# A change to a kernel

A Trainium2 kernel in raw Bass. Each change is traced through the code before it is run; then its result is given, and at the end why.

## The inputs

From the reference program:

~~~python
D_MODEL = 2048
BATCH = 1
SEQ = 512
DEPTH = 2
D_MIX = D_MODEL
N_GROUPS = 4
GROUP_W = D_MIX // N_GROUPS
ROPE_THETA = 500000.0
NORM_EPS = 1e-6
Q_BLOCK = 128
RW_HEAD = 64
RW_HEADS = GROUP_W // RW_HEAD
RW_DECAY_LORA = 32
RW_A_LORA = 32
RW_V_LORA = 32
RW_GN_EPS = 64e-5
RW_COLS = 3 * GROUP_W + RW_DECAY_LORA + RW_A_LORA
ML_HEADS = 4
ML_HEAD = GROUP_W // ML_HEADS
ML_CONV = 4
ML_CHUNK = 64
ML_COLS = 4 * GROUP_W + 2 * ML_HEADS
MLA_HEADS = 4
MLA_V = GROUP_W // MLA_HEADS
MLA_NOPE = 128
MLA_ROPE = 64
MLA_QK = MLA_NOPE + MLA_ROPE
MLA_Q_LORA = 384
MLA_KV_LORA = 256
MLA_COLS = MLA_Q_LORA + MLA_KV_LORA + MLA_ROPE
DA_HEADS = 4
DA_V = GROUP_W // DA_HEADS
DA_QK = DA_V // 2
DA_ROT = DA_QK // 4
DA_COLS = 3 * GROUP_W
IN_WIDTHS = (D_MIX, RW_COLS, ML_COLS, MLA_COLS, DA_COLS)
N_IN = sum(IN_WIDTHS)
kernel_name = 'hybrid_rwkv7_mlstm_mla_diffattn_parallel_heads'
~~~

The reference program's inputs, by name, type and shape:

~~~text
x: float32 [1, 512, 2048]
norm_g: float32 [2, 2048]
w_in: float32 [2, 2048, 7944]
w_out: float32 [2, 2048, 2048]
branch_beta: float32 [2, 4]
rw_mu: float32 [2, 1600]
rw_w0: float32 [2, 512]
rw_w_up: float32 [2, 32, 512]
rw_a0: float32 [2, 512]
rw_a_up: float32 [2, 32, 512]
rw_v0: float32 [1, 512]
rw_v_dn: float32 [1, 512, 32]
rw_v_up: float32 [1, 32, 512]
rw_k_k: float32 [2, 512]
rw_k_a: float32 [2, 512]
rw_r_k: float32 [2, 8, 64]
rw_ln_w: float32 [2, 512]
rw_ln_b: float32 [2, 512]
ml_conv_w: float32 [2, 4, 1024]
ml_conv_b: float32 [2, 1024]
ml_i_b: float32 [2, 4]
ml_f_b: float32 [2, 4]
ml_norm_g: float32 [2, 512]
mla_q_norm_g: float32 [2, 384]
mla_kv_norm_g: float32 [2, 256]
mla_w_q_b: float32 [2, 384, 768]
mla_w_kv_b: float32 [2, 256, 1024]
mla_q_g: float32 [2, 192]
mla_k_g: float32 [2, 192]
da_q_g: float32 [2, 64]
da_k_g: float32 [2, 64]
da_lq1: float32 [2, 64]
da_lk1: float32 [2, 64]
da_lq2: float32 [2, 64]
da_lk2: float32 [2, 64]
da_sub_g: float32 [2, 128]
~~~

## The kernel

This version passes the check below. Parts that the changes do not touch are left out, as marked.

~~~python
from contextlib import ExitStack
import math
import numpy as np
import concourse.bass as bass
from concourse import mybir
BF16 = mybir.dt.bfloat16
F32 = mybir.dt.float32
F32R = mybir.dt.float32r
ALU = mybir.AluOpType
ACT = mybir.ActivationFunctionType
AX = mybir.AxisListType.X
P = 128
D, T, DEPTH = 2048, 512, 2
NT = T // P
KT = D // P
G = 512
EPS = 1e-6
GN_EPS = 64e-5
HEADS = 4
RW_CHUNK = 64
NCH = T // RW_CHUNK
LEVELS = (2, 4, 8, 16, 32)
MASKED = -1e30
Z0 = 0
RW0 = D
RW_COLS = 3 * G + 64
# ... lines 27 to 29 left out
N_IN = DA0 + 3 * G
LANE = 32
PIECES = (
# ... lines 33 to 44 left out
NG = len(PIECES)
TOKEN_MAJOR = (G_MLV, G_DAV)
KV1, KPE_LORA, GATES = (4 * G_MISC + j for j in range(3))
STEPS = NG * KT
EARLY_K = 12
OUT_PARTS = ((0, EARLY_K), (EARLY_K, KT))
OUT = [(4 * q + c, c, k, k == k0, k == k1 - 1) for q, (k0, k1) in enumerate(OUT_PARTS) for c in range(4) for k in range(k0, k1)]
TAIL = 4 * (len(OUT_PARTS) - 1)
TAIL_K = KT - EARLY_K
EARLY = sum(q < TAIL for q, *_ in OUT)
ALL_STEPS = STEPS + len(OUT)
HI_FIRST, HI_LAST = 2 * KT, STEPS + EARLY + 4
N_RAW, N_SPLIT = 6, 4
SPLIT_AHEAD = STEPS + EARLY + 2
LOADED_AHEAD = SPLIT_AHEAD + N_RAW
Y_LOADS = STEPS - KT + 3 + N_RAW + N_SPLIT
def tiles_of(g):
    return 3 if g == G_MISC else 4
ROWS_OF_MEAN = (slice(0, 3), slice(3, 4))
PROJ_TILES = [(n, m) for n in range(STEPS) for m in range(tiles_of(n // KT))]
OUT_TILES = [(n, m) for n in range(STEPS, STEPS + EARLY) for m in range(4)]
FILL = dict(
# ... lines 67 to 83 left out
N_PAR = _at
CONST = {}
_at = 0
for _name, _n in (("ident", P), ("ones", P), ("bones", P), ("eps", 2),
                  ("mask_b", P), ("mask_k", P), ("levels", 5 * 64), ("level1", 64), ("reset", T),
                  ("eye64", 64),
                  ("neg", P), ("rot_mla", 64), ("cos_mla", T), ("sin_mla", T),
                  ("cos_da", T), ("sin_da", T),
                  ("causal", P), ("sel_u", 4 * P), ("sel_f", 4 * P), ("sel_u4", 4)):
    CONST[_name] = (_at, _n)
    _at += _n
N_CONST = _at
ALWAYS = CONST["mask_b"][0]
RW_CONST = (ALWAYS, CONST["neg"][0])
LA_CONST = (CONST["rot_mla"][0], CONST["cos_da"][0])
DA_CONST = (CONST["cos_da"][0], CONST["causal"][0])
ML_CONST = (CONST["causal"][0], N_CONST)
SWAPPED = np.concatenate([np.arange(8, 16), np.arange(0, 8), np.arange(16, 64)])
def constants():
    c = np.zeros((P, N_CONST), np.float32)
    def put(name, a):
        c[:a.shape[0], CONST[name][0]:CONST[name][0] + a.shape[1]] = a
    r, q = np.arange(P)[:, None], np.arange(P)[None, :]
    put("ident", np.eye(P))
    put("ones", np.ones((P, P)))
    same = r // 64 == q // 64
    put("bones", same * 1.0)
    put("eps", np.tile(np.array([[EPS, GN_EPS]]), (P, 1)))
# ... lines 112 to 118 left out
    put("reset", np.tile((np.arange(T) % RW_CHUNK != 0) * 1.0, (P, 1)))
# ... lines 120 to 122 left out
    def tables(rot):
        inv = theta ** (-np.arange(0, rot, 2, dtype=np.float32) / np.float32(rot))
        ang = np.arange(T, dtype=np.float32)[:, None] * inv[None, :]
        return np.cos(ang).T.astype(np.float32), np.sin(ang).T.astype(np.float32)
# ... lines 127 to 129 left out
    def rotation(n, half, block):
        m = np.zeros((n, n), np.float32)
        for b in range(0, n, block):
            for j in range(half):
                m[b + half + j, b + j] = -1.0
                m[b + j, b + half + j] = 1.0
        return m
    put("rot_mla", np.concatenate([rotation(64, 32, 64)] * 2))
    cs, sn = tables(16)
    cd, sd = np.ones((P, T), np.float32), np.zeros((P, T), np.float32)
    for b in (0, 64):
        cd[b:b + 16], sd[b:b + 16] = np.concatenate([cs, cs]), np.concatenate([-sn, sn])
    put("cos_da", cd)
    put("sin_da", sd)
    put("causal", (r <= q) * 1.0)
    su, sf, s4 = np.zeros((36, 4 * P)), np.zeros((100, 4 * P)), np.zeros((36, 4))
    for h in range(HEADS):
        su[h, h * P:(h + 1) * P], su[32 + h, h * P:(h + 1) * P] = 1.0, -1.0
        sf[64 + h, h * P:(h + 1) * P] = 1.0
        s4[h, h], s4[32 + h, h] = 1.0, -1.0
    put("sel_u", su)
    put("sel_f", sf)
    put("sel_u4", s4)
    return c
def parameters(given):
    table = np.zeros((P, DEPTH, N_PAR + 4), np.float32)
    def put(name, layer, values, at=0):
        first = COLS[name]
        table[at:at + values.shape[1], layer, first:first + values.shape[0]] = values.T
    for layer in range(DEPTH):
        for name in ("rw_w0", "rw_a0", "rw_k_k", "rw_k_a", "rw_ln_w", "rw_ln_b", "rw_r_k", "ml_conv_w", "ml_conv_b",
                     "ml_norm_g", "mla_q_norm_g", "mla_kv_norm_g", "da_sub_g", "norm_g"):
            put(name, layer, given[name][layer].reshape(-1, P))
        put("rw_v0", layer, given["rw_v0"][0].reshape(-1, P))
        put("rw_mu", layer, given["rw_mu"][layer, :3 * G].reshape(-1, P))
        table[0:64, layer, COLS["rw_mu"] + 12] = given["rw_mu"][layer, 3 * G:]
        for name in ("mla_q_g", "mla_k_g"):
            table[:, layer, COLS[name]] = given[name][layer, :P]
            for at in (0, 64):
                table[at:at + 64, layer, COLS[name] + 1] = given[name][layer, P:]
        for name in ("da_q_g", "da_k_g"):
            for half in range(2):
                put(name, layer, given[name][layer:layer + 1], 64 * half)
                put(name + "_swapped", layer, given[name][layer:layer + 1, SWAPPED], 64 * half)
        for at, name in ((0, "ml_i_b"), (32, "ml_f_b")):
            put("gate_bias", layer, given[name][layer:layer + 1], at)
        for j, name in enumerate(("da_lq1", "da_lk1", "da_lq2", "da_lk2")):
            table[0:64, layer, COLS["lambdas"] + j] = given[name][layer]
        table[:, layer, N_PAR:] = given["branch_beta"][layer]
    return table
def planned():
    left, plan = PROJ_TILES + OUT_TILES, {}
    def place(name, h=0, j=0, through=None):
        if through is None:
            n = FILL[name][h] if isinstance(FILL[name], tuple) else FILL[name]
        else:
            n = sum(step < (through + 1) * KT for step, _ in left)
        plan[name, h, j] = left[:n]
        del left[:n]
        assert name[:3] == "da_" or all(step < STEPS for step, _ in plan[name, h, j]), name
# ... lines 190 to 242 left out
PLAN = planned()
def tiles_before(g):
    return 4 * g - (g > G_MISC)
def out_end(q):
    return STEPS + sum(r <= q for r, *_ in OUT)
def z_tile(tile):
    return 4 * (G_Z_RW, G_Z_ML, G_Z_LA, G_Z_DA)[tile // 4] + tile % 4
def build(nc, a, out):
    with ExitStack() as ctx:
        def sb(name, shape, dt=F32):
            return ctx.enter_context(nc.sbuf_tensor(name, shape, dt))
        def sem(name):
            return ctx.enter_context(nc.semaphore(name))
# ... lines 256 to 268 left out
        ARENA = 24528
        arena = sb("arena", [P, ARENA])
        def carve(at, *shape):
            n = int(np.prod(shape))
            assert at + n <= ARENA, (at, n)
            v = arena[:, at:at + n]
            if len(shape) == 2:
                v = v.rearrange("p (a b) -> p a b", a=shape[0])
            if len(shape) == 3:
                v = v.rearrange("p (a b c) -> p a b c", a=shape[0], b=shape[1])
            return v
        class Region:
            def __init__(self, at=0):
                self.at = at
            def __call__(self, *shape):
                v = carve(self.at, *shape)
                self.at += int(np.prod(shape))
                return v
        def const(name, region=None, first=0):
            at, n = CONST[name]
            return (always if region is None else region)[:, at - first:at - first + n]
        ps_proj = ctx.enter_context(nc.psum_tensor("ps_proj", [P, 4, 512], F32))
        ps = ctx.enter_context(nc.psum_tensor("ps", [P, 4, 512], F32))
        p_dram = nc.dram_tensor("projected", (4 * NG, P, T), F32, kind="Internal").ap()
        y_hi_dram = nc.dram_tensor("gated_hi", (EARLY_K, P, T), F32, kind="Internal").ap()
        y_lo_dram = nc.dram_tensor("gated_lo", (EARLY_K, P, T), F32, kind="Internal").ap()
        x_dram = out[0].rearrange("(i p) d -> p i d", p=P)
        ident, ones, bones = const("ident"), const("ones"), const("bones")
        eps_col, gn_eps_col = const("eps")[:, 0:1], const("eps")[:, 1:2]
        x_tok = carve(ARENA - NT * D, NT, D)
        def col(name, j=0):
            return par[:, COLS[name] + j:COLS[name] + j + 1]
        beta = par[:, N_PAR:N_PAR + 4]
# ... lines 302 to 316 left out
        rg = Region()
# ... lines 318 to 352 left out
        rg = Region()
# ... lines 354 to 376 left out
        rg = Region()
# ... lines 378 to 395 left out
        assert rg.at <= ARENA - NT * D, rg.at
        rg = Region()
        above_rw = Region(ml_early)
        ml_const = above_rw(ML_CONST[1] - ML_CONST[0])
        ml_lanes = above_rw(2, T)
        ml_gt, ml_sg = ml_lanes[:, 0, :], ml_lanes[:, 1, :]
        ml_in = rg(2, T + 3)
        ml_acc = rg(2, T)
        ml_sil = rg(2, T)
        ml_v = rg(NT, G)
        ml_ucol = rg(NT, 4)
        ml_m, ml_nf = rg(T), rg(T)
        ml_w = rg(NT, T)
        ml_s = rg(NT, T)
        ml_h, ml_den, ml_sq = rg(T), rg(T), rg(T)
        ml_o, ml_oe, ml_rs = rg(T), rg(T), rg(T)
        ml_z, ml_yo, ml_e = rg(T), rg(T), rg(T)
        assert rg.at <= ml_early, rg.at
        causal = const("causal", ml_const, ML_CONST[0])
        sel_u, sel_f = const("sel_u", ml_const, ML_CONST[0]), const("sel_f", ml_const, ML_CONST[0])
        sel_u4 = const("sel_u4", ml_const, ML_CONST[0])
        carry = ones[:, 0:1].to_broadcast([P, T])
        s_setup, s_masks_ready = sem("setup_loaded"), sem("masks_ready")
        s_params_loaded = sem("params_loaded")
        s_x_loaded = [sem(f"x_loaded_{i}") for i in range(NT)]
        s_hi_split = sem("hi_split")
# ... lines 422 to 513 left out
        s_ml_gate_cleared = sem("ml_gate_cleared")
        s_ml_gate_loaded = sem("ml_gate_loaded")
        s_ml_cleared = sem("ml_cleared")
        s_ml_ucol_mm = sem("ml_ucol_mm")
# ... lines 518 to 521 left out
        s_ml_conv = sem("ml_conv")
        s_ml_conv_tanh = sem("ml_conv_tanh")
        s_ml_qk_ready = sem("ml_qk_ready")
        s_ml_gate_abs = sem("ml_gate_abs")
        s_ml_gate_log = sem("ml_gate_log")
        s_ml_gates = sem("ml_gates")
        s_ml_u_mm = sem("ml_u_mm")
        s_ml_max = sem("ml_max")
        s_ml_w_exp = sem("ml_w_exp")
        s_ml_scores_mm = sem("ml_scores_mm")
        s_ml_s_ready = sem("ml_s_ready")
        s_ml_num_mm = sem("ml_num_mm")
        s_ml_h_sq = sem("ml_h_sq")
# ... lines 535 to 558 left out
        def steps_of_weights():
            for g, pieces in enumerate(PIECES):
                for k in range(KT):
                    yield "w_in", k, pieces
            for _, c, k, *_ in OUT:
                yield "w_out", k, [(c * G, G)]
# ... lines 565 to 570 left out
        for layer in range(DEPTH + 1):
# ... lines 572 to 579 left out
            with nc.Block() as block:
# ... lines 581 to 628 left out
                def _(pe):
# ... lines 630 to 659 left out
                    def out_product(n, i, bank):
                        _, _, k, first, last_k = OUT[n - STEPS]
                        w1, w2 = w_hi[:, n % N_SPLIT, :], w_lo[:, n % N_SPLIT, :]
                        y1, y2 = h_hi[:, k, i * P:(i + 1) * P], h_lo[:, k, i * P:(i + 1) * P]
                        for j, (lhsT, rhs) in enumerate(((y1, w1), (y1, w2), (y2, w1))):
                            last = mm(bank[:, i, :], lhsT, rhs, start=(first and j == 0),
                                      stop=(last_k and j == 2))
                        if i == 3:
                            last.then_inc(s_split_used, 1)
                        elif last_k:
                            last.then_inc(s_out_done, 1)
                    def out_early(n, i):
                        q, c, k, first, _ = OUT[n - STEPS]
                        if i == 0:
                            pe.wait_ge(s_raw_split, base + n + 1)
                            if c == 0:
                                pe.wait_ge(s_y_loaded[k // 3], 32)
                        if first:
                            if q:
                                pe.wait_ge(s_out_added, tail * 16 + 4 * (q - 1) + i + 1)
                            elif i == 0:
                                pe.wait_ge(s_proj_copied, tiles_before(NG))
                        out_product(n, i, ps_proj)
                    def fill(name, h=0, j=0):
                        for n, m in PLAN[name, h, j]:
                            (project if n < STEPS else out_early)(n, m)
# ... lines 686 to 747 left out
                    def turn_probs(n, probs, pt, v, h, name):
                        for j in range(NT):
                            for i in range(j, NT):
                                last = turn(ps[:, j, i * P:(i + 1) * P], probs[:, i, j * P:(j + 1) * P], ident)
                        last.then_inc(s_probs_turned, 1)
                        fill(name, h)
                        pe.wait_ge(s_probs_t_copied, NT * (n + 1))
                        for j in range(NT):
                            last = mm(ps[:, 0, j * P:T], v[:, j, h * P:(h + 1) * P], pt[:, j, j * P:T],
                                      start=(j == 0), stop=(j == NT - 1))
                        last.then_inc(s_pv_done, 1)
# ... lines 759 to 971 left out
                        if hp == 0:
                            fill("to_z_rw")
                        fill("rw_gate", hp)
                    fill("to_mlo")
                    fill("ml_first")
                    pe.wait_ge(s_y_ready, 8)
                    pe.wait_ge(s_ml_gate_loaded, 16 * 4)
                    for i in range(NT):
                        last = mm(ps[:, 3, 4 * i:4 * i + 4], ml_gt[0:36, i * P:(i + 1) * P], sel_u4[0:36, :],
                                  start=True, stop=True)
                    last.then_inc(s_ml_ucol_mm, 1)
                    pe.wait_ge(s_ml_ucol_ready, 1)
                    for h in range(HEADS):
                        if h:
                            pe.wait_ge(s_y_ready, 8 + h)
                        mm(ps[:, 0, :], sel_u[0:36, h * P:(h + 1) * P], ml_gt[0:36, :], start=True, stop=True)
                        mm(ps[:, 1, :], sel_f[64:100, h * P:(h + 1) * P], ml_gt[64:100, :], start=True, stop=True
                           ).then_inc(s_ml_u_mm, 1)
                        fill("ml_qk", h)
                        pe.wait_ge(s_ml_max, h + 1)
                        pe.wait_ge(s_ml_qk_ready, h + 1)
                        for i in range(NT):
                            last = mm(ps[:, i, i * P:T], ml_acc[:, 1, i * P:(i + 1) * P], ml_acc[:, 0, i * P:T],
                                      start=True, stop=True)
                        last.then_inc(s_ml_scores_mm, 1)
# ... lines 997 to 1054 left out
                def _(act):
                    counts = [0]
                    def link(ins):
                        counts[0] += 1
                        ins.then_inc(s_act_order, 1)
                        act.wait_ge(s_act_order, counts[0])
# ... lines 1061 to 1074 left out
                    def high_part(at_all):
                        act.wait_ge(s_raw_loaded[at_all % N_RAW], raw_target[at_all])
                        if at_all >= N_SPLIT:
                            act.wait_ge(s_split_used, at_all - N_SPLIT + 1)
                        width = widths[at_all]
                        nc.scalar.activation(w_hi[:, at_all % N_SPLIT, 0:width], raw[:, at_all % N_RAW, 0:width], ACT.Copy
                                             ).then_inc(s_hi_by_act, 1)
                    def fill(name, h=0, j=0):
                        for n, m in PLAN[name, h, j]:
                            if n < STEPS and n % KT == KT - 1:
                                evacuate(n // KT, m)
                            if m == tiles_of(n // KT if n < STEPS else 0) - 1 and n + N_SPLIT < HI_FIRST:
                                high_part(base + n + N_SPLIT)
                    def wait_stored(g):
                        for m in range(4):
                            act.wait_ge(s_stored[m], 16 * (g + 1 - (m == 3 and g >= G_MISC)))
                    def load_z(tile, z):
                        act.dma_start(z, p_dram[z_tile(tile)]).then_inc(s_z_loaded, 16)
                    def tanh_z(n, z, e):
                        act.wait_ge(s_z_loaded, 16 * (n + 1))
                        if n % 4 and n < EARLY_K:
                            act.wait_ge(s_y_kept, 32 * n)
                        nc.scalar.activation(e, z, ACT.Tanh, scale=0.5).then_inc(s_z_tanh, 1)
                    def keep_y(n, tile, yo, z, e):
                        act.wait_ge(s_y_ready, n + 1)
                        if n % 4 < 3:
                            load_z(tile + 1, z)
                        act.wait_ge(s_y_halves, n + 1)
                        act.dma_start(y_hi_dram[tile], e).then_inc(s_y_kept, 16)
                        act.dma_start(y_lo_dram[tile], yo).then_inc(s_y_kept, 16)
                    def rstd(dst, src, n, eps):
                        link(nc.scalar.activation(dst, src, ACT.Ln, scale=1.0 / n, bias=eps))
                        return nc.scalar.activation(dst, dst, ACT.Exp, scale=-0.5)
                    if not tail:
                        act.dma_start(always[:], a["const"][:, 0:ALWAYS]).then_inc(s_setup, 16)
                        act.dma_start(neg_f32, a["const"][:, CONST["neg"][0]:CONST["neg"][0] + P]).then_inc(s_setup, 16)
                        act.dma_start(par_all[:], a["params"]).then_inc(s_params_loaded, 16)
                    squares = [0]
                    def square_x(i, c, n):
                        squares[0] += 1
                        nc.scalar.activation(x_junk[:, 0:n], x_tok[:, i, c * n:(c + 1) * n], ACT.Square,
                                             accum_out=ms_parts[:, i, c:c + 1]).then_inc(s_x_squared, 1)
                        act.wait_ge(s_x_squared, squares[0])
                    def root_of_mean(n, tiles):
                        act.wait_ge(s_x_squares, n + 1)
                        nc.scalar.activation(rs_x[:, tiles], ms[:, tiles], ACT.Sqrt, scale=1.0 / D, bias=EPS).then_inc(s_x_mean, 1)
                    def copy_mean(n, tiles):
                        cols = slice(tiles.start * P, tiles.stop * P)
                        act.wait_ge(s_rs_mm, n + 1)
                        nc.scalar.activation(rs_b[:, cols], ps_proj[:, n, cols], ACT.Copy).then_inc(s_rs_ready, 1)
                    def keep_x(c, tiles=slice(0, NT)):
                        act.wait_ge(s_out_added, 4 * c + tiles.stop)
                        act.dma_start(x_dram[:, tiles, c * G:(c + 1) * G], x_tok[:, tiles, c * G:(c + 1) * G]
                                      ).then_inc(s_out_kept, 16)
# ... lines 1129 to 1166 left out
                    for k in range(KT):
# ... lines 1168 to 1173 left out
                        if k > 3:
                            fill("begin", 0, k)
                    act.dma_start(la_const, a["const"][:, LA_CONST[0]:LA_CONST[1]]).then_inc(s_la_loaded, 16)
                    for k in range(3):
                        by_head = a["mla_w_q_b"][layer, k * P:(k + 1) * P, :].rearrange("p (h c) -> p h c", h=HEADS)
                        act.dma_start(la_wq[:, k, :].rearrange("p (h c) -> p h c", h=HEADS), by_head[:, :, 0:P]).then_inc(s_la_loaded, 16)
                        act.dma_start(la_wq_pe[:, k, :].rearrange("p (h c) -> p h c", h=HEADS), by_head[:, :, P:192]).then_inc(s_la_loaded, 16)
                    act.dma_start(la_wkv, a["mla_w_kv_b"][layer].rearrange("(k p) n -> p k n", p=P)).then_inc(s_la_loaded, 16)
                    fill("to_misc")
# ... lines 1183 to 1190 left out
                    link(nc.scalar.activation(la_rs[:, 1, :], ps[:, 1, :], ACT.Ln, scale=1.0 / 256, bias=EPS))
                    nc.scalar.activation(la_rs, la_rs, ACT.Exp, scale=-0.5).then_inc(s_la_rs_ready, 1)
                    act.wait_ge(s_da_lam_mm, 1)
                    nc.scalar.activation(lam2, ps[:, 3, 0:2], ACT.Exp).then_inc(s_da_lam_exp, 1)
                    fill("la_sums")
                    if tail:
# ... lines 1197 to 1201 left out
                    def copy_turned(n, pt, name):
                        act.wait_ge(s_probs_turned, n + 1)
                        for j in range(NT):
                            nc.scalar.activation(pt[:, j, j * P:T], ps[:, j, j * P:T], ACT.Copy).then_inc(s_probs_t_copied, 1)
                        fill(name, n % HEADS)
                    for h in range(HEADS):
# ... lines 1208 to 1219 left out
                        link(nc.scalar.activation(la_rq, ps[:, 3, 0:NT], ACT.Ln, scale=1.0 / 192, bias=EPS))
                        nc.scalar.activation(la_rskq, la_rskq, ACT.Exp, scale=-0.5).then_inc(s_la_rs_ready, 1)
                        fill("la_qk", h)
                        act.wait_ge(s_row_max, h + 1)
                        for i in range(NT):
                            nc.scalar.activation(la_p[:, i, 0:(i + 1) * P], ps[:, i, 0:(i + 1) * P], ACT.Exp, scale=la_rq[:, i:i + 1], bias=la_mx[:, i:i + 1], accum_out=la_sum[:, i:i + 1]).then_inc(s_probs_exp, 1)
                        fill("la_probs", h)
                        if h:
# ... lines 1228 to 1236 left out
                    act.wait_ge(s_y_kept, 32 * 4)
                    act.dma_start(rw_const, a["const"][:, RW_CONST[0]:RW_CONST[1]]).then_inc(s_rw_first_loaded, 16)
                    act.dma_start(rw_wup[0:32, :], a["rw_w_up"][layer]).then_inc(s_rw_first_loaded, 16)
                    act.dma_start(rw_wup[32:64, :], a["rw_a_up"][layer]).then_inc(s_rw_first_loaded, 16)
                    if mixes_v:
                        act.dma_start(rw_vup[64:96, :], a["rw_v_up"][layer - 1]).then_inc(s_rw_first_loaded, 16)
                        act.dma_start(rw_vdn, a["rw_v_dn"][layer - 1].rearrange("(k p) r -> p k r", p=P)).then_inc(s_rw_first_loaded, 16)
                    act.dma_start(ml_const, a["const"][:, ML_CONST[0]:ML_CONST[1]]).then_inc(s_ml_gate_loaded, 16)
                    act.wait_ge(s_ml_gate_cleared, 1)
                    by_lane = p_dram[GATES, 0:2 * LANE].rearrange("(j r) t -> r j t", j=2)
                    act.dma_start(ml_lanes[0:4], by_lane[0:4]).then_inc(s_ml_gate_loaded, 16)
                    act.dma_start(ml_lanes[32:36], by_lane[4:8]).then_inc(s_ml_gate_loaded, 16)
                    fill("to_v")
                    wait_stored(G_V)
# ... lines 1251 to 1253 left out
                    act.wait_ge(s_ml_gate_abs, 1)
                    link(nc.scalar.activation(ml_sg[32:36, :], ml_sg[32:36, :], ACT.Exp, scale=-1.0))
                    nc.scalar.activation(ml_sg[32:36, :], ml_sg[32:36, :], ACT.Ln, bias=1.0).then_inc(s_ml_gate_log, 1)
                    act.wait_ge(s_rw_shifted, 1)
                    nc.scalar.activation(rw_lora[0:32, 1:T + 1], rw_lora[0:32, 1:T + 1], ACT.Tanh).then_inc(s_rw_lora_tanh, 1)
                    fill("to_k")
                    wait_stored(G_K)
                    act.dma_start(rw_in[:, 0, 1:T + 1], p_dram[4 * G_R]).then_inc(s_rw_rk_loaded, 16)
                    act.dma_start(rw_in[:, 1, 1:T + 1], p_dram[4 * G_K]).then_inc(s_rw_rk_loaded, 16)
                    act.wait_ge(s_ml_gates, 1)
                    act.dma_start(ml_gt[64:68, :], ml_gt[32:36, :]).then_inc(s_ml_gate_loaded, 16)
                    fill("rw_first")
                    for hp in range(4):
                        act.wait_ge(s_rw_lora_mm, hp + 1)
                        link(nc.scalar.activation(rw_t[:, 0, :], ps[:, 0, :], ACT.Tanh, scale=0.5, bias=half_w0[:, hp:hp + 1]))
                        ins = nc.scalar.activation(rw_t[:, 1, :], ps[:, 1, :], ACT.Tanh, scale=0.5, bias=half_a0[:, hp:hp + 1])
                        if mixes_v:
# ... lines 1271 to 1278 left out
                        link(nc.scalar.activation(rw_wm, rw_cm, ACT.Exp))
                        nc.scalar.activation(rw_wi, rw_c, ACT.Exp, scale=-1.0).then_inc(s_rw_decay_exp, 1)
                        act.wait_ge(s_rw_kk_sum, hp + 1)
                        nc.scalar.activation(rw_nr, ps[:, 3, :], ACT.Sqrt).then_inc(s_rw_kk_root, 1)
# ... lines 1283 to 1340 left out
                    wait_stored(G_MLO)
                    act.wait_ge(s_ml_cleared, 1)
                    act.dma_start(ml_v, p_dram[4 * G_MLV:4 * G_MLV + 4].rearrange("j p t -> p j t")).then_inc(s_ml_first_loaded, 16)
                    def load_ml_qk(h):
                        act.dma_start(ml_in[:, 0, 3:T + 3], p_dram[4 * G_MLQ + h]).then_inc(s_ml_qk_loaded, 16)
                        act.dma_start(ml_in[:, 1, 3:T + 3], p_dram[4 * G_MLK + h]).then_inc(s_ml_qk_loaded, 16)
                    def load_ml_o(h):
                        act.dma_start(ml_o, p_dram[4 * G_MLO + h]).then_inc(s_ml_o_loaded, 16)
                    load_ml_qk(0)
                    load_ml_o(0)
                    for h in range(HEADS):
                        if h == 0:
                            fill("ml_first")
                        act.wait_ge(s_ml_conv, h + 1)
                        if h < HEADS - 1:
                            load_ml_qk(h + 1)
                        nc.scalar.activation(ml_sil, ml_acc, ACT.Tanh, scale=0.5).then_inc(s_ml_conv_tanh, 1)
                        act.wait_ge(s_ml_o_loaded, 16 * (h + 1))
                        nc.scalar.activation(ml_oe, ml_o, ACT.Tanh, scale=0.5).then_inc(s_ml_o_tanh, 1)
                        if h < HEADS - 1:
                            act.wait_ge(s_ml_o_tanh, h + 1)
                            load_ml_o(h + 1)
                        if h:
                            tanh_z(8 + h, ml_z, ml_e)
                        fill("ml_qk", h)
                        act.wait_ge(s_ml_max, h + 1)
                        link(nc.scalar.activation(ml_nf, ml_nf, ACT.Exp))
                        for i in range(NT):
                            nc.scalar.activation(ml_w[:, i, i * P:T], ml_w[:, i, i * P:T], ACT.Exp, scale=-1.0).then_inc(s_ml_w_exp, 1)
                        fill("ml_s", h)
                        if h == 0:
                            fill("to_z_ml")
                            wait_stored(G_Z_ML)
# ... lines 1374 to 1381 left out
                    def load_da_qk(h):
                        act.dma_start(da_in[:, 0, :], p_dram[4 * G_DAQ + h]).then_inc(s_da_loaded, 16)
                        act.dma_start(da_in[:, 1, :], p_dram[4 * G_DAK + h]).then_inc(s_da_loaded, 16)
                    def load_da_swapped(h):
                        for b in (0, 64):
                            for to, of in ((b, b + 8), (b + 8, b)):
                                act.dma_start(da_sw[to:to + 8], p_dram[4 * G_DAQ + h:4 * G_DAK + h + 1:4, of:of + 8].rearrange("s p t -> p s t")
                                              ).then_inc(s_da_swapped, 16)
                    def square_qk(h):
                        act.wait_ge(s_da_loaded, 32 * (h + 1))
                        link(nc.scalar.activation(da_sq, da_in, ACT.Square))
                        link(nc.scalar.activation(da_g[:, 0, :], da_in[:, 0, :], ACT.Copy, scale=col("da_q_g")))
                        nc.scalar.activation(da_g[:, 1, :], da_in[:, 1, :], ACT.Copy, scale=col("da_k_g")).then_inc(s_da_squared, 1)
                        if h < HEADS - 1:
                            act.wait_ge(s_da_squared, h + 1)
                            load_da_qk(h + 1)
                    fill("to_dak")
                    wait_stored(G_DAK)
                    load_da_qk(0)
                    act.dma_start(da_const, a["const"][:, DA_CONST[0]:DA_CONST[1]]).then_inc(s_da_first_loaded, 16)
                    act.dma_start(x_tok, x_dram if tail else a["x"][0].rearrange("(i p) d -> p i d", p=P)
                                  ).then_inc(s_x_prefetched, 16)
# ... lines 1404 to 1410 left out
                    for h in range(HEADS):
                        act.wait_ge(s_da_sums, h + 1)
                        link(nc.scalar.activation(da_rsk, ps[:, 1, :], ACT.Ln, scale=1.0 / 64, bias=EPS))
                        link(nc.scalar.activation(da_rq, ps[:, 0, 0:2 * NT], ACT.Ln, scale=1.0 / 64, bias=EPS))
                        nc.scalar.activation(da_rskq, da_rskq, ACT.Exp, scale=-0.5).then_inc(s_da_rs_ready, 1)
                        if h == 0:
                            fill("da_sums", h)
                        for half in range(2):
# ... lines 1419 to 1423 left out
                            for b in range(4):
                                i = 2 * half + b // 2
                                nc.scalar.activation(da_p[:, b, 0:(i + 1) * P], ps[:, b, 0:(i + 1) * P], ACT.Exp, scale=da_rq[:, 4 * half + b:4 * half + b + 1], bias=da_mx[:, b:b + 1], accum_out=da_sum[:, b:b + 1]).then_inc(s_da_probs_exp, 1)
                        if h == 0:
                            fill("da_half", h)
# ... lines 1429 to 1431 left out
                        if h < HEADS - 1:
                            square_qk(h + 1)
                        act.wait_ge(s_pv_done, HEADS + h + 1)
                        nc.scalar.activation(da_osq, ps[:, 0, :], ACT.Square).then_inc(s_da_osq_ready, 1)
                        act.wait_ge(s_da_osum_mm, h + 1)
# ... lines 1437 to 1441 left out
                def _(dve):
                    counts = [0]
                    v = nc.vector
                    def link(ins):
                        counts[0] += 1
                        ins.then_inc(s_dve_order, 1)
                        dve.wait_ge(s_dve_order, counts[0])
                    MUL, ADD, SUB, MAX, MIN = ALU.mult, ALU.add, ALU.subtract, ALU.max, ALU.min
                    def gate(n, j, z, e, yo, y):
# ... lines 1451 to 1459 left out
                        if n < EARLY_K:
                            link(v.tensor_copy(e.bitcast(F32R), yo))
                            v.tensor_tensor(yo.bitcast(F32R), yo, e, SUB).then_inc(s_y_halves, 1)
                    def add_tile(q, i, bank):
                        if i < 3:
                            dve.wait_ge(s_out_done, (3 * (q - TAIL) if q >= TAIL else 12 * tail + 3 * q) + i + 1)
                        else:
                            dve.wait_ge(s_split_used, (tail_base if q >= TAIL else base) + out_end(q))
                        part = x_tok[:, i, (q % 4) * G:(q % 4 + 1) * G]
                        v.tensor_tensor(part, part, bank[:, i, :], ADD).then_inc(s_out_added, 1)
# ... lines 1470 to 1486 left out
                    def inverse_root(n, tiles):
                        n_tiles = tiles.stop - tiles.start
                        dve.wait_ge(s_x_squared, 12 + tiles.stop if tail else 2 * tiles.stop)
                        v.tensor_reduce(ms[:, tiles], ms_parts[:, tiles, 0:pieces_of_x], AX, ADD).then_inc(s_x_squares, 1)
                        dve.wait_ge(s_x_mean, n + 1)
                        link(v.reciprocal(rs_x[:, tiles], rs_x[:, tiles]))
                        v.tensor_tensor(rs_diag[:, tiles, :], ident[:, None, :].to_broadcast([P, n_tiles, P]), rs_x[:, tiles, None].to_broadcast([P, n_tiles, P]), MUL).then_inc(s_rs_diag, 1)
# ... lines 1494 to 1505 left out
                    def scale_h(k):
                        dve.wait_ge(s_x_turned, k + 1)
                        if k >= 4:
                            dve.wait_ge(s_h_split, k - 3)
                        v.scalar_tensor_tensor(out=h_whole[:, k % 4, :], in0=ps[:, k % 4, :], scalar=col("norm_g", k), in1=rs_b, op0=MUL, op1=MUL).then_inc(s_h_scaled, 1)
                    dve.wait_ge(s_rs_ready, 2)
                    scale_h(0)
                    for k in range(KT):
                        if k + 1 < KT:
                            scale_h(k + 1)
                        dve.wait_ge(s_h_hi_ready, k + 1)
                        v.tensor_tensor(h_lo[:, k, :], h_whole[:, k % 4, :], h_hi[:, k, :].bitcast(F32), SUB).then_inc(s_h_split, 1)
                    dve.wait_ge(s_la_loaded, 16 * 12)
                    link(v.tensor_tensor(la_sq, la_in, la_in, MUL))
# ... lines 1520 to 1531 left out
                    def row_maxima(mx, banks, scales):
                        for b, i in banks:
                            link(v.tensor_reduce(mx[:, b:b + 1], ps[:, b, 0:(i + 1) * P], AX, MAX))
                        return v.scalar_tensor_tensor(out=mx, in0=mx, scalar=-1.0, in1=scales, op0=MUL, op1=MUL)
# ... lines 1536 to 1564 left out
                    def shift(x, mu, rows_=slice(0, P)):
                        link(v.tensor_tensor(rw_d[rows_, :], x[rows_, 0:T], x[rows_, 1:T + 1], SUB))
                        return v.scalar_tensor_tensor(out=x[rows_, 1:T + 1], in0=rw_d[rows_, :],
                                                      scalar=mu[rows_, :], in1=x[rows_, 1:T + 1], op0=MUL, op1=ADD)
# ... lines 1569 to 1572 left out
                    link(v.memset(rw_v[:, :, 0:1], 0.0))
                    gates, forget = slice(0, 36), slice(32, 36)
                    dve.wait_ge(s_ml_gate_cleared, 1)
                    dve.wait_ge(s_ml_gate_loaded, 16 * 3)
                    link(v.scalar_tensor_tensor(out=ml_gt[gates, :], in0=ml_lanes[gates, 1, :], scalar=gate_bias[gates, :], in1=ml_gt[gates, :], op0=ADD, op1=ADD))
                    v.scalar_tensor_tensor(out=ml_sg[forget, :], in0=ml_gt[forget, :], scalar=-1.0, in1=ml_gt[forget, :], op0=MUL, op1=MAX).then_inc(s_ml_gate_abs, 1)
                    dve.wait_ge(s_ml_gate_log, 1)
                    link(v.scalar_tensor_tensor(out=ml_sg[forget, :], in0=ml_gt[forget, :], scalar=0.0, in1=ml_sg[forget, :], op0=MIN, op1=SUB))
                    v.tensor_tensor_scan(ml_gt[forget, :], carry[forget, :], ml_sg[forget, :], 0.0, MUL, ADD).then_inc(s_ml_gates, 1)
                    dve.wait_ge(s_rw_first_loaded, 16 * rw_loads)
                    shift(rw_lora, col("rw_mu", 12), slice(0, 64)).then_inc(s_rw_shifted, 1)
                    dve.wait_ge(s_rw_shifted, 1)
                    for j in range(4):
                        ins = shift(rw_v[:, j, :], col("rw_mu", 8 + j))
                        if j < 3:
# ... lines 1588 to 1592 left out
                    for hp in range(4):
# ... lines 1594 to 1603 left out
                        link(v.tensor_tensor_scan(rw_c, reset, decay, 0.0, MUL, ADD))
                        v.tensor_tensor(rw_cm, rw_c, decay, SUB).then_inc(s_rw_decay, 1)
                        dve.wait_ge(s_rw_decay, hp + 1)
                        if mixes_v:
# ... lines 1608 to 1634 left out
                        for f, (dst, mask) in enumerate(((rw_gb, mask_b), (rw_gk, mask_k))):
# ... lines 1636 to 1642 left out
                            if f == 0:
                                link(v.tensor_tensor(rw_xt, rw_gb[:, :, 0:64], level1[:, None, :].to_broadcast([P, 8, 64]), MUL))
                                v.tensor_tensor(rw_xt, eye64[:, None, :].to_broadcast([P, 8, 64]), rw_xt, SUB).then_inc(s_rw_xt_first, 1)
                        n_levels = len(LEVELS)
                        for lv in range(n_levels):
# ... lines 1648 to 1651 left out
                            if lv < n_levels - 1:
                                dve.wait_ge(s_rw_x_mm, (n_levels - 1) * hp + lv + 1)
                                x = rw_x.rearrange("p (h i) c -> p h (i c)", h=2)
                                v.tensor_tensor(x, x, ps[:, 0:2, 256:512], SUB).then_inc(s_rw_x_stepped, 1)
                        dve.wait_ge(s_rw_xt_mm, n_levels * (hp + 1))
                        xt = rw_xt.rearrange("p (h i) c -> p h (i c)", h=2)
                        v.tensor_tensor(xt, xt, ps[:, 2:4, 0:256], SUB).then_inc(s_rw_xt_stepped, 1)
                        dve.wait_ge(s_rw_pu_mm, hp + 1)
                        v.tensor_copy(rw_pu[:, 4:8, :], ps[:, 1, :].rearrange("p (i c) -> p i c", i=NT)).then_inc(s_rw_pu_ready, 1)
# ... lines 1661 to 1698 left out
                    def convolve(h):
                        dve.wait_ge(s_ml_qk_loaded, 32 * (h + 1))
                        for s, n in ((0, h), (1, 4 + h)):
                            link(v.tensor_scalar(ml_acc[:, s, :], ml_in[:, s, 3:T + 3], col("ml_conv_w", 24 + n), col("ml_conv_b", n), MUL, ADD))
                            for tap in (2, 1, 0):
                                ins = v.scalar_tensor_tensor(out=ml_acc[:, s, :], in0=ml_in[:, s, tap:tap + T], scalar=col("ml_conv_w", 8 * tap + n), in1=ml_acc[:, s, :], op0=MUL, op1=ADD)
                                if s and not tap:
                                    ins.then_inc(s_ml_conv, 1)
                                else:
                                    link(ins)
                    convolve(0)
                    for h in range(HEADS):
                        dve.wait_ge(s_ml_u_mm, h + 1)
                        link(v.tensor_tensor_scan(ml_m, carry, ps[:, 0, :], 0.0, MUL, MAX))
                        link(v.scalar_tensor_tensor(out=ml_nf, in0=ps[:, 1, :], scalar=-1.0, in1=ml_m, op0=MUL, op1=SUB))
                        for i in range(NT):
                            ins = v.tensor_scalar(ml_w[:, i, i * P:T], ml_m[:, i * P:T], ml_ucol[:, i, h:h + 1], 0.0, SUB, MAX)
                            if i == NT - 1:
                                ins.then_inc(s_ml_max, 1)
                            else:
                                link(ins)
# ... lines 1720 to 1723 left out
                        for i in range(NT):
                            link(v.scalar_tensor_tensor(out=ml_s[:, i, i * P:T], in0=ps[:, i, i * P:T], scalar=0.25 * float(P) ** -0.5, in1=ml_w[:, i, i * P:T], op0=MUL, op1=MUL))
                            ins = v.tensor_tensor(ml_s[:, i, i * P:(i + 1) * P], ml_s[:, i, i * P:(i + 1) * P], causal, MUL)
                            if i == NT - 1:
                                ins.then_inc(s_ml_s_ready, 1)
# ... lines 1729 to 1743 left out
                    def split_y(k, y):
                        link(v.tensor_copy(h_hi[:, k, :], y))
                        v.tensor_tensor(h_lo[:, k, :], y, h_hi[:, k, :].bitcast(F32), SUB).then_inc(s_y_split, 1)
                    def fill(name, h=0, j=0):
                        for n, i in PLAN[name, h, j]:
                            if n >= STEPS:
                                q, _, _, _, last_k = OUT[n - STEPS]
                                if last_k:
                                    if q == 0 and i == 0:
                                        dve.wait_ge(s_x_prefetched, 16)
                                    add_tile(q, i, ps_proj)
# ... lines 1755 to 1798 left out
_INS = ["x", "w_in", "w_out", "rw_w_up", "rw_a_up", "rw_v_dn", "rw_v_up", "mla_w_q_b", "mla_w_kv_b"]
_OUT = ((1, T, D), "float32")
def kernel(**inputs):
# ... lines 1802 to 1808 left out
    for name, a in given.items():
        arrays[f"in_{name}_dram"] = a
        args[name] = nc.dram_tensor(f"in_{name}_dram", a.shape, mybir.dt.from_np(a.dtype), kind="ExternalInput").ap()
    out = nc.dram_tensor("out_0_dram", _OUT[0], mybir.dt.from_np(np.dtype(_OUT[1])), kind="ExternalOutput").ap()
# ... lines 1813 to 1816 left out
~~~

## The check

Each version is built for the chip and then run in the instruction-level simulator with its race detector on. The run must end, and the outputs must be finite and agree with the reference within bounds. A version can fail by a data race, a semaphore race, a deadlock, NaN or inf, wrong values, a read of memory that it has not written, or a refusal by the build. The simulator fills memory that was never written with NaN and refuses most reads of bytes that still belong to an earlier tile. The race detector takes semaphore waits and drains, with what follows from them, as order. Queue order serves between TensorE's matmuls and transposes, except in the row-tile case below; on another engine it does not order a compute instruction's write after an earlier compute instruction's read, whatever the distance. It also counts as data races, when nothing orders them, two engines on one PSUM bank and 32-partition quadrant, reads included; two matmuls from different row tiles of one tiling mode into one bank and quadrant; and two Pool instructions in which different Q7 cores both read or both write the same 16 partitions, the cores being counted from each operand's start partition. A wait on an engine's compute instruction covers its earlier compute instructions. Most reads of SBUF or PSUM bytes last written under another tensor's name are refused, padding included.

## Change 1, to the kernel above

~~~diff
--- before.py
+++ after.py
@@ -89,7 +89,7 @@
                   ("eye64", 64),
                   ("neg", P), ("rot_mla", 64), ("cos_mla", T), ("sin_mla", T),
                   ("cos_da", T), ("sin_da", T),
-                  ("causal", P), ("sel_u", 4 * P), ("sel_f", 4 * P), ("sel_u4", 4)):
+                  ("causal", P), ("sel_u4", 4)):
     CONST[_name] = (_at, _n)
     _at += _n
 N_CONST = _at
@@ -142,13 +142,9 @@
     put("cos_da", cd)
     put("sin_da", sd)
     put("causal", (r <= q) * 1.0)
-    su, sf, s4 = np.zeros((36, 4 * P)), np.zeros((100, 4 * P)), np.zeros((36, 4))
+    s4 = np.zeros((36, 4))
     for h in range(HEADS):
-        su[h, h * P:(h + 1) * P], su[32 + h, h * P:(h + 1) * P] = 1.0, -1.0
-        sf[64 + h, h * P:(h + 1) * P] = 1.0
         s4[h, h], s4[32 + h, h] = 1.0, -1.0
-    put("sel_u", su)
-    put("sel_f", sf)
     put("sel_u4", s4)
     return c
 def parameters(given):
@@ -292,6 +288,7 @@
         p_dram = nc.dram_tensor("projected", (4 * NG, P, T), F32, kind="Internal").ap()
         y_hi_dram = nc.dram_tensor("gated_hi", (EARLY_K, P, T), F32, kind="Internal").ap()
         y_lo_dram = nc.dram_tensor("gated_lo", (EARLY_K, P, T), F32, kind="Internal").ap()
+        rows_dram = nc.dram_tensor("gate_rows", (HEADS, 2, T), F32, kind="Internal").ap()
         x_dram = out[0].rearrange("(i p) d -> p i d", p=P)
         ident, ones, bones = const("ident"), const("ones"), const("bones")
         eps_col, gn_eps_col = const("eps")[:, 0:1], const("eps")[:, 1:2]
@@ -399,12 +396,13 @@
         ml_const = above_rw(ML_CONST[1] - ML_CONST[0])
         ml_lanes = above_rw(2, T)
         ml_gt, ml_sg = ml_lanes[:, 0, :], ml_lanes[:, 1, :]
+        ml_rows = above_rw(2, T)
         ml_in = rg(2, T + 3)
         ml_acc = rg(2, T)
         ml_sil = rg(2, T)
         ml_v = rg(NT, G)
         ml_ucol = rg(NT, 4)
-        ml_m, ml_nf = rg(T), rg(T)
+        ml_mn = rg(2, 2, T)
         ml_w = rg(NT, T)
         ml_s = rg(NT, T)
         ml_h, ml_den, ml_sq = rg(T), rg(T), rg(T)
@@ -412,7 +410,6 @@
         ml_z, ml_yo, ml_e = rg(T), rg(T), rg(T)
         assert rg.at <= ml_early, rg.at
         causal = const("causal", ml_const, ML_CONST[0])
-        sel_u, sel_f = const("sel_u", ml_const, ML_CONST[0]), const("sel_f", ml_const, ML_CONST[0])
         sel_u4 = const("sel_u4", ml_const, ML_CONST[0])
         carry = ones[:, 0:1].to_broadcast([P, T])
         s_setup, s_masks_ready = sem("setup_loaded"), sem("masks_ready")
@@ -525,7 +522,8 @@
         s_ml_gate_abs = sem("ml_gate_abs")
         s_ml_gate_log = sem("ml_gate_log")
         s_ml_gates = sem("ml_gates")
-        s_ml_u_mm = sem("ml_u_mm")
+        s_ml_rows_stored = sem("ml_rows_stored")
+        s_ml_rows_loaded = sem("ml_rows_loaded")
         s_ml_max = sem("ml_max")
         s_ml_w_exp = sem("ml_w_exp")
         s_ml_scores_mm = sem("ml_scores_mm")
@@ -975,19 +973,17 @@
                     fill("to_mlo")
                     fill("ml_first")
                     pe.wait_ge(s_y_ready, 8)
-                    pe.wait_ge(s_ml_gate_loaded, 16 * 4)
+                    pe.wait_ge(s_ml_gate_loaded, 16 * 3)
+                    pe.wait_ge(s_ml_gates, 1)
                     for i in range(NT):
                         last = mm(ps[:, 3, 4 * i:4 * i + 4], ml_gt[0:36, i * P:(i + 1) * P], sel_u4[0:36, :],
                                   start=True, stop=True)
                     last.then_inc(s_ml_ucol_mm, 1)
                     pe.wait_ge(s_ml_ucol_ready, 1)
                     for h in range(HEADS):
+                        fill("ml_qk", h)
                         if h:
                             pe.wait_ge(s_y_ready, 8 + h)
-                        mm(ps[:, 0, :], sel_u[0:36, h * P:(h + 1) * P], ml_gt[0:36, :], start=True, stop=True)
-                        mm(ps[:, 1, :], sel_f[64:100, h * P:(h + 1) * P], ml_gt[64:100, :], start=True, stop=True
-                           ).then_inc(s_ml_u_mm, 1)
-                        fill("ml_qk", h)
                         pe.wait_ge(s_ml_max, h + 1)
                         pe.wait_ge(s_ml_qk_ready, h + 1)
                         for i in range(NT):
@@ -1261,7 +1257,8 @@
                     act.dma_start(rw_in[:, 0, 1:T + 1], p_dram[4 * G_R]).then_inc(s_rw_rk_loaded, 16)
                     act.dma_start(rw_in[:, 1, 1:T + 1], p_dram[4 * G_K]).then_inc(s_rw_rk_loaded, 16)
                     act.wait_ge(s_ml_gates, 1)
-                    act.dma_start(ml_gt[64:68, :], ml_gt[32:36, :]).then_inc(s_ml_gate_loaded, 16)
+                    link(nc.scalar.activation(ml_rows[0:HEADS, 1, :], ml_rows[0:HEADS, 1, :], ACT.Exp))
+                    act.dma_start(rows_dram, ml_rows[0:HEADS]).then_inc(s_ml_rows_stored, 16)
                     fill("rw_first")
                     for hp in range(4):
                         act.wait_ge(s_rw_lora_mm, hp + 1)
@@ -1344,9 +1341,13 @@
                     def load_ml_qk(h):
                         act.dma_start(ml_in[:, 0, 3:T + 3], p_dram[4 * G_MLQ + h]).then_inc(s_ml_qk_loaded, 16)
                         act.dma_start(ml_in[:, 1, 3:T + 3], p_dram[4 * G_MLK + h]).then_inc(s_ml_qk_loaded, 16)
+                    def load_ml_rows(h):
+                        act.dma_start(ml_mn[:, h % 2], rows_dram[h].partition_broadcast(P)).then_inc(s_ml_rows_loaded, 16)
                     def load_ml_o(h):
                         act.dma_start(ml_o, p_dram[4 * G_MLO + h]).then_inc(s_ml_o_loaded, 16)
                     load_ml_qk(0)
+                    act.wait_ge(s_ml_rows_stored, 16)
+                    load_ml_rows(0)
                     load_ml_o(0)
                     for h in range(HEADS):
                         if h == 0:
@@ -1364,7 +1365,8 @@
                             tanh_z(8 + h, ml_z, ml_e)
                         fill("ml_qk", h)
                         act.wait_ge(s_ml_max, h + 1)
-                        link(nc.scalar.activation(ml_nf, ml_nf, ACT.Exp))
+                        if h < HEADS - 1:
+                            load_ml_rows(h + 1)
                         for i in range(NT):
                             nc.scalar.activation(ml_w[:, i, i * P:T], ml_w[:, i, i * P:T], ACT.Exp, scale=-1.0).then_inc(s_ml_w_exp, 1)
                         fill("ml_s", h)
@@ -1578,7 +1580,12 @@
                     v.scalar_tensor_tensor(out=ml_sg[forget, :], in0=ml_gt[forget, :], scalar=-1.0, in1=ml_gt[forget, :], op0=MUL, op1=MAX).then_inc(s_ml_gate_abs, 1)
                     dve.wait_ge(s_ml_gate_log, 1)
                     link(v.scalar_tensor_tensor(out=ml_sg[forget, :], in0=ml_gt[forget, :], scalar=0.0, in1=ml_sg[forget, :], op0=MIN, op1=SUB))
-                    v.tensor_tensor_scan(ml_gt[forget, :], carry[forget, :], ml_sg[forget, :], 0.0, MUL, ADD).then_inc(s_ml_gates, 1)
+                    link(v.tensor_tensor_scan(ml_gt[forget, :], carry[forget, :], ml_sg[forget, :], 0.0, MUL, ADD))
+                    heads = slice(0, HEADS)
+                    link(v.tensor_copy(ml_sg[heads, :], ml_gt[forget, :]))
+                    link(v.tensor_tensor(ml_rows[heads, 1, :], ml_gt[heads, :], ml_sg[heads, :], SUB))
+                    link(v.tensor_tensor_scan(ml_rows[heads, 0, :], carry[heads, :], ml_rows[heads, 1, :], 0.0, MUL, MAX))
+                    v.scalar_tensor_tensor(out=ml_rows[heads, 1, :], in0=ml_sg[heads, :], scalar=-1.0, in1=ml_rows[heads, 0, :], op0=MUL, op1=SUB).then_inc(s_ml_gates, 1)
                     dve.wait_ge(s_rw_first_loaded, 16 * rw_loads)
                     shift(rw_lora, col("rw_mu", 12), slice(0, 64)).then_inc(s_rw_shifted, 1)
                     dve.wait_ge(s_rw_shifted, 1)
@@ -1708,9 +1715,8 @@
                                     link(ins)
                     convolve(0)
                     for h in range(HEADS):
-                        dve.wait_ge(s_ml_u_mm, h + 1)
-                        link(v.tensor_tensor_scan(ml_m, carry, ps[:, 0, :], 0.0, MUL, MAX))
-                        link(v.scalar_tensor_tensor(out=ml_nf, in0=ps[:, 1, :], scalar=-1.0, in1=ml_m, op0=MUL, op1=SUB))
+                        ml_m, ml_nf = ml_mn[:, h % 2, 0, :], ml_mn[:, h % 2, 1, :]
+                        dve.wait_ge(s_ml_rows_loaded, 16 * (h + 1))
                         for i in range(NT):
                             ins = v.tensor_scalar(ml_w[:, i, i * P:T], ml_m[:, i * P:T], ml_ucol[:, i, h:h + 1], 0.0, SUB, MAX)
                             if i == NT - 1:
~~~

### Trace

1. The diff, hunk by hunk.
   - `CONST` loses `sel_u` and `sel_f` (512 columns each); `constants()` stops filling them.
   - `rows_dram` (4, 2, 512) is added in DRAM.
   - `ml_rows` [P,2,T] is added in `above_rw`; `ml_mn` [P,2,2,T] replaces `ml_m, ml_nf`; views `sel_u`, `sel_f` go.
   - `s_ml_u_mm` gives way to `s_ml_rows_stored` and `s_ml_rows_loaded`.
   - PE: the gate wait drops to 48, a wait on `s_ml_gates` is added, two matmuls per head into `ps` banks 0 and 1 go, and `fill("ml_qk", h)` moves ahead of the `s_y_ready` wait.
   - ACT: the partition 32-to-64 copy becomes an Exp on `ml_rows` and a store; `load_ml_rows(h)` is added; the per-head Exp of `ml_nf` goes.
   - DVE: four linked instructions and a final one build `ml_rows`; the per-head scan and `ml_nf` computation become a wait on `s_ml_rows_loaded`.

2. Constants. `ML_CONST` runs from `causal` to `N_CONST`: 128 + 4 = 132 columns, formerly 1156. `sel_u4` keeps rows h at +1 and 32+h at -1. `put` uses `CONST` offsets, so table and views agree. No printed line still uses the removed views.

3. Space. `above_rw` held 1156 + 1024 = 2180 floats; it now holds 132 + 1024 + 1024 = 2180, the same extent. The lower region: `ml_in` 1030, `ml_acc` 1024, `ml_sil` 1024, `ml_v` 2048, `ml_ucol` 16 give 5142; `ml_mn` ends at 7190, `ml_w` 9238, `ml_s` 11286, then nine rows of 512 end at 15894, formerly 14870. `x_tok` starts at 24528 - 8192 = 16336, so these tiles stay below it. `assert rg.at <= ml_early` depends on a left-out value; the total cannot be compared.

4. Is the algebra the same? Before, bank 0 held row h minus row 32+h, thus i - F; bank 1 held F; m was the scan from 0 with MUL by one, then MAX; nf was -F - m, followed by Exp. Now `ml_sg[heads]` receives F, `ml_rows[..,1]` becomes i - F, `ml_rows[..,0]` its running maximum, then `ml_rows[..,1]` becomes -F - m, and ACT applies Exp. Values match per head. Exp stays bounded as before, since m is at least i - F and so nf is at most -i.

5. Are those instructions ordered and legal? The forget scan, copy, subtraction and max scan are each inside `link`, so each is waited for. The last reads `ml_sg` and row 0 and overwrites row 1, whose reader was linked. The copy from partitions 32..35 to 0..3 has one input; the subtraction has both inputs at partition 0, so the Trainium skill's warning on SBUF inputs in different quadrants (VectorE page) does not apply. `ml_sg[0:4]` was last read by the linked bias addition. Rows 0..3 of both `ml_rows` lanes are written before ACT or the store reads them.

6. PE ucol matmuls. `ml_gate_loaded` now gets three DMAs: `ml_const` and two lane loads, 48 in all, equal to the new wait. The scan into `ml_gt[32:36]` reaches PE through `s_ml_gates` = 1, on a later DVE instruction. Formerly this came through the fourth DMA. Rows 4..31 rely on the same clearing. No printed reader of `ml_gt[64:]` remains.

7. Store and reload. ACT waits `s_ml_gates`, links its Exp, then stores `ml_rows[0:4]`, shape [4,2,512], into `rows_dram`, same shape. `act.wait_ge(s_ml_rows_stored, 16)` precedes `load_ml_rows(0)`; by the Trainium skill's DMA page the full 16 means the data landed. The source `rows_dram[h]` is [2,512] broadcast to [128,2,512]; the destination `ml_mn[:, h % 2]` is [128,2,512]. A repeated source element is allowed.

8. Can increments of two row loads mix? Load 0 brings 16. DVE at h=0 waits 16, makes `ml_w`, raises `s_ml_max` to 1; ACT then issues load 1 into slot 1. DVE at h=1 waits 32; `s_ml_max` = 2 lets load 2 into slot 0. Load 3 follows `s_ml_max` = 3 and goes to slot 1; the last wait is 64. Only one is in flight at a time.

9. Does load 2 overwrite slot 0 while head 0 still needs `ml_nf`? The `ml_nf` reader is in partly omitted DVE lines of head 0's loop body. Head 1's last `ml_w` instruction comes later on DVE, and a wait on it covers earlier ones. With a reader in that body, the load is ordered. Load 1 touches slot 1, unused by head 0. For load 3, `s_ml_max` = 3 covers head 1 likewise. A single buffer would have raced here; the parity closes it.

10. First use of `ml_mn` over RWKV bytes. Load 0 follows `act.wait_ge(s_ml_cleared, 1)`, the gate already used for `ml_v` and `ml_in` loads. What precedes the clear, and the offsets of `rw_yo` and `rw_e` with their outgoing DMAs, are left out. The shift by 1024 floats likewise moves `ml_yo` and `ml_e` against the DA region. Neither can be decided from printed lines; this is the residual risk. `ml_lanes` also moves 1024 lower, against unseen LA tiles, though `ml_const` formerly occupied those bytes.

11. Removed `s_ml_u_mm` wait. It gave DVE the bank 0 and 1 data, no longer read. At h=0 it also put PE's earlier reads before the `ml_w` writes. The ucol copy depends on `s_ml_ucol_mm`, a later PE instruction than the RWKV matmuls, but its writer is in left-out lines. For h above 0, `ml_w` was last read by linked DVE products in the previous head.

12. PSUM. Score matmuls write banks 0..3 after `s_y_ready` of 8+h, `s_ml_max` and `s_ml_qk_ready`. At h=0 bank 3's ucol values have been consumed, since PE waited `s_ml_ucol_ready`. Banks 0 and 1 now get the guard that banks 2 and 3 already had. The moved fill uses `ps_proj`, not `ps`.

13. Deadlock? At h, PE runs `fill("ml_qk", h)` and then waits for `s_y_ready` 8+h, which needs the previous head's matmuls, already issued. In head h's body, the only wait ahead of DVE's `ml_w` is the one for the row load, issued by ACT before the head loop or after `s_ml_max` = h. ACT's evacuations follow waits on DVE's convolution and z, neither of which needs the new fill. The fill order is unchanged. No cycle appears.

14. Layers. Waits restart at 1 and 16 per layer, so a reset exists in left-out lines; it cannot name `s_ml_u_mm`, which no longer exists, so it is probably generic. Each new semaphore's final value (16 and 64) is waited for.

15. Weighing. No printed line shows a fault. The riskiest new access is the broadcast DMA into `ml_mn`; its reuse is closed by `act.wait_ge(s_ml_max, h + 1)` with `h % 2`. First use rests on `s_ml_cleared`, and the region shift on unseen offsets; a data race there is the main alternative. The forecast is a pass.

Verdict before the run: it passes the check (chance of passing: 77 in 100).

### Result

The version passed the check. It also gave the right result on a Trainium2 chip.

## Why change 1 passed

A near version failed with a semaphore race:

~~~text
SemaphoreRace: Activation (I-9574) increments semaphore 223:ml_rows_loaded from 16 to 32 and is not ordered after DVE (I-10905)'s wait for it >= 16, which can be met by Activation (I-9569) (incremented it to 16) and also by this update: on hardware the wait may pass after either.
~~~

From that version to this one:

~~~diff
--- before.py
+++ after.py
@@ -1356,5 +1356,4 @@
                         if h < HEADS - 1:
                             load_ml_qk(h + 1)
-                            load_ml_rows(h + 1)
                         nc.scalar.activation(ml_sil, ml_acc, ACT.Tanh, scale=0.5).then_inc(s_ml_conv_tanh, 1)
                         act.wait_ge(s_ml_o_loaded, 16 * (h + 1))
@@ -1367,4 +1366,6 @@
                         fill("ml_qk", h)
                         act.wait_ge(s_ml_max, h + 1)
+                        if h < HEADS - 1:
+                            load_ml_rows(h + 1)
                         for i in range(NT):
                             nc.scalar.activation(ml_w[:, i, i * P:T], ml_w[:, i, i * P:T], ACT.Exp, scale=-1.0).then_inc(s_ml_w_exp, 1)
~~~

The easiest place to break is the shared count `s_ml_rows_loaded`. All four row loads raise it by 16, and DVE waits for `16 * (h + 1)`. The increment of load h+1 must be ordered after DVE's wait for load h or after the increment of load h.

`act.wait_ge(s_ml_max, h + 1)` before `load_ml_rows(h + 1)` ensures this. DVE raises `s_ml_max` on the last `ml_w` instruction of head h, which follows that head's rows wait. So the step from 16 to 32 comes after the wait for 16.

The near version issued the load after only `act.wait_ge(s_ml_conv, h + 1)`. `convolve(0)` stands before the head loop on DVE, so `s_ml_conv` reaches 1 before DVE meets the wait for 16. The message names this case: the Activation increment from 16 to 32 is not ordered after DVE's wait for 16. Nor is it ordered after the increment to 16, since no printed ACT line waits for load 0 before load 1 is issued. The Trainium skill's DMA page gives the chip hazard: two DMAs in flight on one semaphore can fill each other's count while data is still missing. The near version on a chip: not run.

The same `s_ml_max` wait, with `h % 2`, orders reuse of a slot of `ml_mn`: load 2 waits for `s_ml_max` = 2, past head 0's body on DVE. The first fill from `rows_dram` is held by `act.wait_ge(s_ml_rows_stored, 16)`.

The trace in hindsight. The forecast was right. Step 8 decided it: it ran the counts 16, 32 and 64 and tied each further load to `s_ml_max`, the very tie the near version lacked. Step 9 added the reuse of the slots.

Several steps rested on left-out lines: step 3 on `ml_early`, step 9 on the reader of `ml_nf`, step 10 on what precedes `s_ml_cleared` and on the shifted offsets, step 11 on the writer of `ml_ucol`, and step 14 on the reset between layers. The pass shows that the assert on `ml_early` holds and that the check found no race or stale read at the shifted tiles or across layers. The lines themselves stay unseen.

To carry over. When a matmul result is replaced by per-head DMA loads that share one counting semaphore, check that the next load's increment is ordered after the consumer's wait for the previous load or after the previous load's increment. A signal from work the consumer does earlier, here `s_ml_conv`, does not serve.
